# A change to a kernel

A Trainium2 kernel in raw Bass. Each change is traced through the code before it is run; then its result is given, and at the end why.

## The inputs

From the reference program:

~~~python
D_MODEL = 1024
BATCH = 1
SEQ = 512
DEPTH = 1
GRID_W = 64
CTX_LEN = 256
N_HEADS = 16
Q_RANK = 256
KV_RANK = 128
NOPE_DIM = 64
ROPE_DIM = 32
V_DIM = 64
ROPE_THETA = 10000.0
Q_BLOCK = 128
ATTN_SCALE = (NOPE_DIM + ROPE_DIM) ** -0.5
CONV_CH = D_MODEL
CONV_WIDTH = 31
CONV_HALF = CONV_WIDTH // 2
P_HEADS = 8
N_KEYS = 128
N_EXPERTS = N_KEYS * N_KEYS
P_DK = 256
P_TOPK = 16
P_CHUNK = 128
EPS = 1e-6
OFF_Q = 0
OFF_KV = Q_RANK
OFF_CONV = Q_RANK + KV_RANK + ROPE_DIM
OFF_GATE = OFF_CONV + 2 * CONV_CH
N_IN = OFF_GATE + 2 * D_MODEL
DEPTH_2 = 2
N_MIXERS = 2
N_A = (DEPTH_2 + 1) // 2
N_B = DEPTH_2 // 2
A_HEADS = 16
A_QK_DIM = 64
A_V_DIM = 64
A_KV_RANK = 256
IDX_HEADS = 8
IDX_DIM = 64
TOPK_MAX = 256
A_SPLITS = [A_HEADS * A_QK_DIM,
            A_HEADS * A_QK_DIM + A_KV_RANK,
            A_HEADS * A_QK_DIM + A_KV_RANK + IDX_HEADS * IDX_DIM,
            A_HEADS * A_QK_DIM + A_KV_RANK + IDX_HEADS * IDX_DIM + IDX_DIM]
A_IN = A_SPLITS[-1] + IDX_HEADS
def setup_inputs(seed=0):
    out = dict(first_inputs(seed))
    for name, value in second_inputs(seed + 1).items():
        if name != "x":
            out[name + "_2"] = value
    return out
def setup_inputs(seed=0):
    import zlib
    import numpy as np
    out = dict(_drawn_inputs(seed))
    spreads = {}
    factors = {'ctx': 3.555,
     'norm1_g': 5.769,
     'q_norm_g': 8.0,
     'kv_norm_g': 8.0,
     'conv_b': 6.969,
     'conv_ln_g': 5.741,
     'conv_ln_b': 8.0,
     'ada_b_2': 3.517,
     'a_kv_norm_2': 8.0,
     'b_subln_2': 8.0}
    for name, (base, spread) in spreads.items():
        noise = np.random.default_rng([zlib.crc32(name.encode()), seed]).standard_normal(out[name].shape)
        drawn = base * np.exp(spread * noise) if base else spread * noise
        out[name] = __import__('jax').numpy.asarray(drawn.astype(out[name].dtype))
    for name, factor in factors.items():
        out[name] = (out[name] * factor).astype(out[name].dtype)
    return out
~~~

## The kernel

This version passes the check below. Parts that the changes do not touch are left out, as marked.

~~~python
from contextlib import ExitStack
import numpy as np
import concourse.bass as bass
from concourse import mybir
F32 = mybir.dt.float32
F32R = mybir.dt.float32r
U32 = mybir.dt.uint32
ACT = mybir.ActivationFunctionType
ALU = mybir.AluOpType
AX = mybir.AxisListType
P = 128
D = 1024
KC = D // P
T = 512
TC = 256
TB = T // P
KEYS = T + TC
HEADS = 16
PAIRS = HEADS // 2
NOPE, ROPE, VD = 64, 32, 64
QK = NOPE + ROPE
CONV_W = 31
HALF_W = CONV_W // 2
PEER_H, TOPK, NK = 8, 16, 128
MEET_G = 10
MEETS = 24
IDX_H = 8
SEL = 128
FF = 4096
EPS1, EPS2 = 1e-6, 1e-5
NEG = -1e30
LOWEST = -3.0e38
TAKEN = -1.0e38
SCALE1 = float(QK) ** -0.5
SCALE2 = 64.0 ** -0.5
IW_SCALE = float(IDX_H) ** -0.5 * 64.0 ** -0.5
ALPHA = 4.0 ** 0.25
LAM_INIT = 0.8 - 0.6 * float(np.exp(-0.3))
BUCKETS = 32
GRID_W = 64
RING = 4
AHEAD = 3
R_IN = 0
R_CONV = 1
R_GATE = R_CONV + 4
R_MLA = R_GATE + 4
R_WO = R_MLA + 2
R_PW = R_WO + 2
R_OUT = R_PW + 2
R_PQ = R_OUT + 2
R_UP = R_PQ + 10
R_G = R_UP + 4
R_UV = R_G + 8
R_DSA_IN = R_UV + 46
R_DSA = R_DSA_IN + 2
R_AWO = R_DSA + 4
R_MLP1 = R_AWO + 2
R_DIFF = R_MLP1 + 16
R_BWO = R_DIFF + 6
R_MLP2 = R_BWO + 2
ROUNDS = R_MLP2 + 16
CHUNK_ROUNDS = NK // RING
EARLY = 18
LATE = CHUNK_ROUNDS - EARLY
MOD_UP = 16
MODX_N = 32 + 96
MBLK = 8
MBLKS = MODX_N // MBLK
# ... lines 69 to 76 left out
PACK = _at
BIAS_Z = 640
def down_round(q):
    if q < 2 * LATE:
        return q // 2 if q % 2 == 0 else EARLY + q // 2
    return q - LATE
SAVED_AT = [q for q in range(CHUNK_ROUNDS) if down_round(q) < EARLY]
def build(nc, w_all, w_mods, w_modc, x_t, ctx_t, pack, trig, sub_keys, rel_bias, bias_hot, b_lambda, out):
    gates_dram = nc.dram_tensor("gates_scratch", [16, P, T], F32).ap()
    peer_gate_dram = nc.dram_tensor("peer_gate_scratch", [16, P, P * 32], F32).ap()
    act_dram = nc.dram_tensor("act_scratch", [EARLY, P, RING, T], F32).ap()
    bias_row_dram = nc.dram_tensor("bias_row_scratch", [HEADS, P, BIAS_Z], F32)
    bias_rows = bias_row_dram.ap()
    with ExitStack() as ctx:
        def sem(name):
            return ctx.enter_context(nc.semaphore(name))
        base = (nc.sbuf_base + 127) // 128 * 128
        def at(kb, name, shape, dt=F32):
            return nc.alloc_sbuf_tensor_at(name, shape, dt, offset=base + int(kb * 1024))
# ... lines 96 to 100 left out
        X = at(56, "X", [P, KC, T])
        RH = at(72, "RH", [P, KC, T], F32R)
        RL = at(88, "RL", [P, KC, T], F32R)
# ... lines 104 to 111 left out
        MOD = at(123.5, "MOD", [P, MOD_UP, 2])
        MODX = at(123.625, "MODX", [P, MODX_N])
# ... lines 114 to 122 left out
        iota = at(125, "iota", [P, P])
        S = 125.5
        ypad = at(S, "ypad", [P, KC, T + 2 * HALF_W])
        KT = [at(S + 17 + 3 * m, f"KT{m}", [P, KEYS]) for m in range(2)]
        CQH = at(S + 23, "CQH", [P, 2, T], F32R)
        CQL = at(S + 27, "CQL", [P, 2, T], F32R)
        CKH = at(S + 31, "CKH", [P, KEYS], F32R)
        CKL = at(S + 34, "CKL", [P, KEYS], F32R)
        trig_sb = at(S + 37, "trig_sb", [P, T])
        CX = at(S + 39, "CX", [P, KC, TC])
        CH = at(S + 47, "CH", [P, KC, TC], F32R)
        CL = at(S + 55, "CL", [P, KC, TC], F32R)
# ... lines 135 to 137 left out
        QT = [at(S + 39 + 2 * m, f"QT{m}", [P, T]) for m in range(2)]
        VT = at(S + 43, "VT", [P, KEYS])
        Vk = at(S + 46, "Vk", [P, 6, P])
        Pm = [at(S + kb, f"Pm{j}", [P, KEYS]) for j, kb in enumerate((49, 52, 67))]
        PT = at(S + 55, "PT", [P, 6, T])
        Mg = at(S + 17, "Mg", [P, KC, T])
        gate_sb = at(S + 33, "gate_sb", [P, KC, T])
        VH = at(S + 49, "VH", [P, KC, T], F32R)
        VL = at(S + 65, "VL", [P, KC, T], F32R)
        SK = at(S, "SK", [P, 16, P])
# ... lines 148 to 154 left out
        top_f = [at(S + 27 + m / 4, f"top_f{m}", [P, TB, TOPK]) for m in range(2)]
        best = at(S + 27.5, "best", [P, TB, TOPK])
        best_i = at(S + 27.75, "best_i", [P, TB, TOPK], U32)
        half_i = [at(S + 28 + m / 4, f"half_i{m}", [P, TB, TOPK], U32) for m in range(2)]
        half_f = [at(S + 28.5 + m / 4, f"half_f{m}", [P, TB, TOPK]) for m in range(2)]
        zsum = at(S + 29, "zsum", [P, TB * PEER_H])
        zmax = at(S + 29.25, "zmax", [P, TB * PEER_H])
        E = [at(S + 76 + 2 * m, f"E{m}", [P, TB, PEER_H, TOPK]) for m in range(3)]
        mod_sum = [at(S + 74 + 4 * j, f"mod_sum{j}", [P, MBLK * P]) for j in range(2)]
        sc_sb = [at(S + 32 + 2 * g, f"sc_sb{g}", [P, TB, NK]) for g in range(16)]
        act_out = [at(104 + 2 * c, f"act_out{c}", [P, T]) for c in range(RING)]
        act_in = [at(104 + 8 * j, f"act_in{j}", [P, RING, T]) for j in range(2)]
        Gs = [at(S + 16 * j, f"Gs{j}", [P, P, 32]) for j in range(2)]
        A1 = [at(S + 54 + 4 * j, f"A1_{j}", [P, 8, P]) for j in range(2)]
        B1 = [at(S + 62 + 4 * j, f"B1_{j}", [P, 8, P]) for j in range(2)]
        ET = [at(S + 70 + 2 * m, f"ET{m}", [P, T]) for m in range(3)]
        Y = at(S, "Y", [P, KC, T])
        GL = [at(S + 16 + 8 * j, f"GL{j}", [P, 16, P]) for j in range(2)]
        WH = [at(S + 32 + 8 * j, f"WH{j}", [P, RING, T], F32R) for j in range(2)]
        WL = [at(S + 48 + 8 * j, f"WL{j}", [P, RING, T], F32R) for j in range(2)]
        ge = [at(S + 64 + 2 * j, f"ge{j}", [P, T]) for j in range(RING)]
        wf = [at(S + 72 + 2 * j, f"wf{j}", [P, T]) for j in range(2)]
        KVH = at(S, "KVH", [P, 2, T], F32R)
        KVL = at(S + 4, "KVL", [P, 2, T], F32R)
        M = [None] + [at(S + 8 + 2 * b, f"M{b + 1}", [P, T]) for b in range(3)]
        kvT = at(S + 14, "kvT", [P, 2, T])
        iqT = at(S + 18, "iqT", [P, 4, T])
        ikT = at(S + 26, "ikT", [P, T])
        iwT = at(S + 28, "iwT", [P, T])
        IW = at(S + 30, "IW", [P, TB, IDX_H])
        top8 = at(S + 30.25, "top8", [P, 4, 8])
# ... lines 186 to 198 left out
        OH = at(S + 46, "OH", [P, KC, T], F32R)
        OL = at(S + 62, "OL", [P, KC, T], F32R)
        HH = at(S, "HH", [P, 16, T], F32R)
        HL = at(S + 32, "HL", [P, 16, T], F32R)
        Y2 = at(S + 64, "Y2", [P, KC, T])
        ps = ctx.enter_context(nc.psum_tensor("ps", [P, 8, T], F32))
        psf = ps[:].rearrange("p b t -> p (b t)")
        def bank(b, n=T):
            return psf[:, b * T:b * T + n]
        def col(name, k=0, n=1):
            c = _cols[name] + k
            return pk[:, c:c + n]
# ... lines 211 to 225 left out
        in_evac_a, in_evac_d = sem("in_evac_a"), sem("in_evac_d")
        sig_done, glu_done = sem("sig_done"), sem("glu_done")
        gate_free = sem("gate_free")
        gate_out = [sem(f"gate_out{j}") for j in range(2)]
        gen_done, q_evac, k_evac, v_evac, vt_done, v_ready = (
            sem("gen_done"), sem("q_evac"), sem("k_evac"), sem("v_evac"), sem("vt_done"), sem("v_ready"))
        s_done, max_done, exp_done, p_done, tp_done, tp_evac, pv_done, o_hi, o_lo = (
            sem("s_done"), sem("max_done"), sem("exp_done"), sem("p_done"), sem("tp_done"),
            sem("tp_evac"), sem("pv_done"), sem("o_hi"), sem("o_lo"))
        tap_done = sem("tap_done")
        wo_evac, pw_evac, out_evac, m_hi = sem("wo_evac"), sem("pw_evac"), sem("out_evac"), sem("m_hi")
        gate_in = sem("gate_in")
        q_ready, sc_done, sc_evac = sem("q_ready"), sem("sc_done"), sem("sc_evac")
        z_ready, z_exp = sem("z_ready"), sem("z_exp")
        e_tp, hot_done, g_mm, g_evac = sem("e_tp"), sem("hot_done"), sem("g_mm"), sem("g_evac")
        g_out = [sem(f"g_out{j}") for j in range(2)]
        gl_in = [sem(f"gl_in{j}") for j in range(2)]
        up_free = sem("up_free")
        act_saved = [sem(f"act_saved{x}") for x in range(2)]
        act_back = [sem(f"act_back{j}") for j in range(2)]
        w_done, wh_done, wl_done, acc_mm, acc_done = (
            sem("w_done"), sem("wh_done"), sem("wl_done"), sem("acc_mm"), sem("acc_done"))
        ix_evac, iw_tp, ix_mm, ix_relu, ix_add = (
            sem("ix_evac"), sem("iw_tp"), sem("ix_mm"), sem("ix_relu"), sem("ix_add"))
        ix_scored, ix_masked = sem("ix_scored"), sem("ix_masked")
        bias_mm, bias_ev, bias_out = sem("bias_mm"), sem("bias_ev"), sem("bias_out")
        awo_evac, bwo_evac = sem("awo_evac"), sem("bwo_evac")
        lam_in, lam_exp = sem("lam_in"), sem("lam_exp")
        iota_made, keys_in, bias_tables, relb_made = (
            sem("iota_made"), sem("keys_in"), sem("bias_tables"), sem("relb_made"))
        out_done = sem("out_done")
# ... lines 257 to 264 left out
            def __missing__(self, k):
                return 0
        def meet(e, who, tally):
            tally["meet"] += 1
            e.drain().then_inc(met[who], 1)
            for n in met:
                if n != who:
                    e.wait_ge(met[n], tally["meet"])
        def split_hi(act, r, j):
            act.wait_ge(landed[j], 16 * r + 16)
            if not (isinstance(r, int) and r == 0):
                act.wait_ge(unit_done, RING * r + j + 1 - RING)
            nc.scalar.activation(w_hi[j][:], raw[j][:], ACT.Copy).then_inc(hi_done, 1)
        def split_lo(dve, r, j):
            dve.wait_ge(hi_done, RING * r + j + 1)
            nc.vector.tensor_tensor(w_lo[j][:], raw[j][:], w_hi[j][:].bitcast(F32),
                                    ALU.subtract).then_inc(lo_done, 1)
        def ahead(r, j):
            return (r, j + AHEAD) if j + AHEAD < RING else (r + 1, j + AHEAD - RING)
        def hi_ahead(act, r, j):
            split_hi(act, *ahead(r, j))
        def lo_ahead(dve, r, j):
            split_lo(dve, *ahead(r, j))
        def product(slot, weight_tiles, out_ap, rhs_pairs, start=True, stop=True):
            last = None
            n = len(weight_tiles)
            for x, (k, (rh, rl)) in enumerate(zip(weight_tiles, rhs_pairs)):
                nc.tensor.matmul(out_ap, w_hi[slot][:, k, :], rh, start=start and x == 0, stop=False)
                nc.tensor.matmul(out_ap, w_hi[slot][:, k, :], rl, start=False, stop=False)
                last = nc.tensor.matmul(out_ap, w_lo[slot][:, k, :], rh, start=False,
                                        stop=stop and x == n - 1)
            return last
        def slab(h, l, lo=0, n=8):
            return [(h[:, k, :], l[:, k, :]) for k in range(lo, lo + n)]
        def pe_unit(pe, r, j, b, pairs, start=True, stop=True):
            pe.wait_ge(lo_done, RING * r + j + 1)
            return product(j, range(8), bank(b), pairs, start, stop)
        def pe_mod(pe, out_ap, tile):
            for k in range(8):
                mm = nc.tensor.matmul(out_ap, tile[:, k, :], cvec[:, k, 0:2],
                                      start=(k == 0), stop=(k == 7))
            mm.then_inc(mod_used, 1)
        def pe_colsum(pe, n, par, at_col):
            pe.wait_ge(mod_add, n * 8 + 8)
            for x in range(MBLK):
                mm = nc.tensor.matmul(ps[:, 7, bass.ds(at_col + 2 * x, 2)], mod_sum[par][:, x * P:(x + 1) * P],
                                      ones[:, 0:2], start=True, stop=True)
            mm.then_inc(sum_used, 1)
        def act_squares(act, tl, src, n, w, ready=None):
            for k in range(n):
                if ready is not None:
                    ready(k)
                if tl["sq"] >= 2:
                    act.wait_ge(sq_used, tl["sq"] - 1)
                nc.scalar.activation(sq[tl["sq"] % 2][:, 0:w], src(k), ACT.Square).then_inc(sq_done, 1)
                tl["sq"] += 1
        def pe_sums(pe, tl, n, w, b=4):
            if tl["root"]:
                pe.wait_ge(root_done, tl["root"])
            tl["root"] += 1
            for k in range(n):
                pe.wait_ge(sq_done, tl["sq"] + 1)
                nc.tensor.matmul(bank(b, w), ones[:], sq[tl["sq"] % 2][:, 0:w], start=(k == 0),
                                 stop=(k == n - 1)).then_inc(sq_used, 1)
                tl["sq"] += 1
        def act_root(act, tl, n, w, e, b=4):
            act.wait_ge(sq_used, tl["sq"])
            if tl["root"]:
                act.wait_ge(rinv_done, tl["root"])
            nc.scalar.activation(root[:, 0:w], bank(b, w), ACT.Sqrt, bias=eps[:, e:e + 1],
                                 scale=1.0 / (n * P)).then_inc(root_done, 1)
            tl["root"] += 1
        def dve_rinv(dve, tl, w):
            tl["root"] += 1
            dve.wait_ge(root_done, tl["root"])
            nc.vector.reciprocal(rinv[:, 0:w], root[:, 0:w]).then_inc(rinv_done, 1)
            dve.drain()
        def dve_scaled(dve, tl, src, n, w, hi=None, lo=None):
            def low(k):
                dve.wait_ge(norm_f, tl["f"] + k + 1)
                nc.vector.tensor_tensor(lo(k), f_sb[(tl["f"] + k) % 2][:, 0:w], hi(k).bitcast(F32),
                                        ALU.subtract).then_inc(norm_lo, 1)
# ... lines 347 to 359 left out
        def act_affine(act, tl, n, w, func, a, b, hi=None, dst=None):
            for k in range(n):
                g = tl["f"]
                act.wait_ge(norm_t, tl["t"] + 1)
                if hi is not None:
# ... lines 365 to 367 left out
                    nc.scalar.activation(f_sb[g % 2][:, 0:w], t_sb[g % 2][:, 0:w], func, bias=b(k),
                                         scale=a(k)).then_inc(norm_f, 1)
                    tl["lo"] += 1
                else:
                    nc.scalar.activation(dst(k), t_sb[g % 2][:, 0:w], func, bias=b(k),
                                         scale=a(k)).then_inc(norm_f, 1)
                tl["f"] += 1
                tl["t"] += 1
        def pe_means(pe, tl, src):
            for k in range(KC):
                pe_mean(pe, tl, src, k)
        def pe_mean(pe, tl, src, k, made=False):
            if made:
                tl["made"] += 1
                pe.wait_ge(x_made, tl["made"])
            mm = nc.tensor.matmul(bank(5), ones[:], src(k), start=(k == 0), stop=(k == KC - 1))
            if k == KC - 1:
                mm.then_inc(sums_done, 1)
                tl["mean"] += 1
        def dve_centre(dve, tl, src):
            tl["mean"] += 1
            dve.wait_ge(sums_done, tl["mean"])
            nc.vector.tensor_scalar(rinv[:], bank(5), 1.0 / D, None, ALU.mult)
            dve.drain()
            for k in range(KC):
                nc.vector.tensor_tensor(src(k), src(k), rinv[:], ALU.subtract).then_inc(centred, 1)
            dve.drain()
        def act_centred(act, tl):
            def ready(k):
                tl["cen"] += 1
                act.wait_ge(centred, tl["cen"])
            return ready
# ... lines 400 to 402 left out
        def pe_dense8(pe, r0, evac, pairs, tl=None):
            for n in range(8):
                if n >= 4:
                    pe.wait_ge(evac, n - 3)
                pe_unit(pe, r0 + n // 4, n % 4, n % 4, pairs).then_inc(unit_done, 1)
                if tl is not None and n >= 2:
                    pe_mean(pe, tl, xk, n - 2, made=True)
            if tl is not None:
                pe_mean(pe, tl, xk, 6, made=True)
                pe_mean(pe, tl, xk, 7, made=True)
        @block.sync
        def _(sp):
            def weights(r, j):
                sp.wait_ge(lo_done, RING * r + j + 1 - RING)
                sp.dma_start(raw[j][:].rearrange("p a b -> p (a b)"),
                             w_all[r * RING + j]).then_inc(landed[j], 16)
# ... lines 419 to 509 left out
        def order(a):
            return [(m, b) for m in range(2) for b in range(TB)] if a == 0 else \
                   [(m, b) for b in range(TB) for m in range(2)]
        def act_residual_norm(act, tl, r0, layer, which):
            for n in range(8):
                hi_ahead(act, r0 + n // 4, n % 4)
            act_post(act, tl, layer, which)
# ... lines 517 to 530 left out
        def act_attention(act, tl, a):
# ... lines 532 to 534 left out
            with act.Fori(0, PAIRS // body) as i:
                for pp in range(body):
# ... lines 537 to 551 left out
                    if a == 1:
                        act.wait_ge(unit_done, rnd(3))
                        sc.activation(q2[:], bank(7), ACT.Copy, scale=SCALE2).then_inc(A["q_ev"], 1)
                    act.wait_ge(A["vt"], p + 1)
                    act.wait_ge(A["pv"], (2, 1)[a] * p)
                    sc.activation(v2[:].rearrange("p c k -> p (c k)"), bank(4), ACT.Copy).then_inc(A["vr"], 1)
                    turns = (8, 4)[a]
                    def turned(x):
                        b = x % 4
                        act.wait_ge(A["tp"], turns * p + x + 1)
                        if b == 0:
                            act.wait_ge(A["pv"], (2, 1)[a] * p + x // 4)
                        sc.activation(PT2[:, 0:b + 1, b * P:(b + 1) * P],
                                      bank(4 + x % 2, (b + 1) * P).rearrange("p (c k) -> p c k", k=P),
                                      ACT.Copy).then_inc(A["te"], 1)
                    for n, (m, b) in enumerate(tiles):
                        w = (b + 1) * P
# ... lines 569 to 584 left out
                    if a == 0:
                        sc.activation(OH[:, p, :], bank(6), ACT.Copy).then_inc(A["oh"], 1)
                    else:
                        sc.activation(sq[0][:], bank(6), ACT.Square).then_inc(A["osq"], 1)
                        act.wait_ge(A["oss"], p + 1)
                        sc.activation(root[:], bank(7), ACT.Sqrt, bias=eps[:, 1:2],
                                      scale=1.0 / P).then_inc(A["rt"], 1)
                        act.wait_ge(A["oh"], p + 1)
                        act.wait_ge(A["ol"], p)
                        sc.activation(OH[:, p, :], t_sb[0][:], ACT.Copy, scale=lam[:, 5:6])
                        sc.activation(f_sb[0][:], t_sb[0][:], ACT.Copy, scale=lam[:, 5:6]).then_inc(A["ort"], 1)
        def act_mlp(act, tl, a, r0):
            sc, L = nc.scalar, mlp[a]
            act.drain().then_inc(L["free"], RING)
            with act.Fori(0, 2) as i:
                for n in range(16):
# ... lines 601 to 605 left out
                    act.wait_ge(L["sq"], 16 * i + n + 1)
                    sc.activation(HH[:, n, :], f_sb[n % 2][:], ACT.Copy).then_inc(L["hh"], 1)
                for n in range(16):
                    hi_ahead(act, r0 + i * 8 + 4 + n // 4, n % 4)
        @block.scalar
        def _(act):
# ... lines 612 to 630 left out
            for j in range(RING):
                hi_ahead(act, R_IN, j)
                if j < 2:
                    act.wait_ge(unit_done, j + 1)
                    sc.activation(cqT[:, j, :], bank(j), ACT.Copy).then_inc(in_evac_a, 1)
            with act.Fori(0, 4) as i:
                for j in range(RING):
# ... lines 638 to 664 left out
            def keys_values(i, pp):
                p = i * 4 + pp
                act.wait_ge(gen_done, 4 * p + 1)
                act.wait_ge(s_done, 8 * p)
                sc.activation(KT[0][0:NOPE, :], psf[0:NOPE, 0:KEYS], ACT.Copy)
                sc.activation(KT[1][0:NOPE, :], psf[NOPE:P, 0:KEYS], ACT.Copy).then_inc(k_evac, 1)
                act.wait_ge(gen_done, 4 * p + 2)
                act.wait_ge(vt_done, p)
                sc.activation(VT[:], bank(2, KEYS), ACT.Copy).then_inc(v_evac, 1)
            with act.Fori(0, 2) as i:
                for pp in range(4):
# ... lines 676 to 681 left out
                    sc.activation(Vk[:].rearrange("p c k -> p (c k)"), bank(4, KEYS),
                                  ACT.Copy).then_inc(v_ready, 1)
                    def turned(n):
                        act.wait_ge(tp_done, 8 * p + n + 1)
                        if n == 0 or n == 4:
                            act.wait_ge(pv_done, 2 * p + n // 4)
                        sc.activation(PT[:, :, (n % 4) * P:(n % 4 + 1) * P],
                                      bank(4, KEYS).rearrange("p (c k) -> p c k", c=6),
                                      ACT.Copy).then_inc(tp_evac, 1)
                    for n in range(8):
                        act.wait_ge(max_done, 8 * p + n + 1)
# ... lines 693 to 702 left out
                    act.wait_ge(pv_done, 2 * p + 2)
                    sc.activation(RH[:, p, :], bank(6), ACT.Copy).then_inc(o_hi, 1)
            meet(act, "act", tl)
            act.dma_start(gate_sb[:], gates_dram[0:8].rearrange("k p t -> p k t")).then_inc(gate_in, 16)
# ... lines 707 to 715 left out
            for n in range(8):
                hi_ahead(act, R_PW + n // 4, n % 4)
                act.wait_ge(pw_evac, n + 1)
                sc.activation(RH[:, n, :], Mg[:, n, :], ACT.Copy).then_inc(m_hi, 1)
            meet(act, "act", tl)
            for n in range(8):
# ... lines 722 to 728 left out
            act.dma_start(SK[:], sub_keys).then_inc(keys_in, 16)
            def scores_out(g):
                act.wait_ge(sc_done, g + 1)
                sc.activation(sc_sb[g][:].rearrange("p b k -> p (b k)"), bank(6 + g % 2),
                              ACT.Copy).then_inc(sc_evac, 1)
            def queries_out(i, r):
                for j in range(RING):
                    g = RING * i + j
                    hi_ahead(act, r, j)
                    act.wait_ge(unit_done, RING * r + j + 1)
                    if g >= 2:
                        act.wait_ge(sc_done, g - 1)
                    sc.activation(qs[g % 2][:], bank(4 + g % 2), ACT.Copy).then_inc(q_ready, 1)
                    if g:
                        scores_out(g - 1)
            def act_early(r, n, c):
                hi_ahead(act, r, c)
                act.wait_ge(unit_done, RING * r + c + 1)
                act.wait_ge(act_saved[c % 2], 32 * n + 16 * (c // 2))
                sc.activation(act_out[c][:], bank(c), ACT.Gelu).then_inc(up_free, 1)
                act.wait_ge(up_free, RING * n + c + 1 + RING)
                act.dma_start(act_dram[n, :, c, :], act_out[c][:]).then_inc(act_saved[c % 2], 16)
            act.drain().then_inc(up_free, RING)
            queries_out(0, R_PQ)
            for i in range(1, 4):
                r = R_PQ + 3 * i - 2
                queries_out(i, r)
                for x in range(2):
                    for c in range(RING):
                        act_early(r + 1 + x, 2 * i - 2 + x, c)
            for x in range(4):
                for c in range(RING):
                    act_early(R_UP + x, 6 + x, c)
                    if x == 0 and c == 0:
                        scores_out(15)
            act.wait_ge(z_ready, 1)
            ev = E[2][:].rearrange("p a b c -> p (a b c)")
            sc.activation(ev, ev, ACT.Exp).then_inc(z_exp, 1)
            meet(act, "act", tl)
            for m in range(3):
                act.wait_ge(e_tp, m + 1)
                sc.activation(ET[m][:], bank(4 + m), ACT.Copy)
            act.drain().then_inc(e_tp, 1)
            with act.Fori(0, 8) as i:
                for b in range(2):
                    act.wait_ge(g_out[b], 16 * i)
                    for s in range(8):
                        act.wait_ge(g_mm, 16 * i + 8 * b + s + 3)
                        sc.activation(Gs[b][:, :, 4 * s:4 * s + 4],
                                      bank(4 + s % 4).rearrange("p (t e) -> p e t", t=4),
                                      ACT.Copy).then_inc(g_evac, 1)
                        if s % 4 == 3:
                            act_early(i + R_G, i + 10, 2 * b + s // 4)
            for x in range(2):
                act.wait_ge(act_saved[x], 32 * EARLY)
            meet(act, "act", tl)
            def act_gelus(r, n):
                for c in range(RING):
                    act.wait_ge(unit_done, RING * r + c + 1)
                    sc.activation(ge[c][:], bank(c), ACT.Gelu).then_inc(up_free, 1)
            def act_w(q, par, c):
                act.wait_ge(w_done, RING * q + c + 1)
                sc.activation(WH[par][:, c, :], wf[c % 2][:], ACT.Copy).then_inc(wh_done, 1)
            def act_up(r, weighed):
                for c in range(RING):
                    hi_ahead(act, r, c)
                    act_w(*weighed[c])
            def act_down(r, first, second):
                split_hi(act, r, 3)
                for at in first:
                    act_w(*at)
                split_hi(act, r + 1, 0)
                split_hi(act, r + 1, 1)
                for at in second:
                    act_w(*at)
                split_hi(act, r + 1, 2)
# ... lines 805 to 834 left out
            for n in range(8):
# ... lines 836 to 838 left out
                if dst is not None:
                    sc.activation(dst, bank(n), ACT.Copy).then_inc(ix_evac, 1)
                else:
                    sc.activation(iwT[0:IDX_H, :], psf[0:IDX_H, n * T:(n + 1) * T], ACT.Copy,
                                  scale=IW_SCALE).then_inc(ix_evac, 1)
            act.drain()
            act_squares(act, tl, lambda k: kvT[:, k, :], 2, T)
# ... lines 846 to 848 left out
            act.wait_ge(bias_mm, 1)
            sc.activation(brow[:], psf[0:HEADS, 6 * T:6 * T + BIAS_Z], ACT.Copy).then_inc(bias_ev, 1)
            act.wait_ge(bias_ev, 1)
            act.dma_start(bias_rows, brow[:].unsqueeze(1).to_broadcast([HEADS, P, BIAS_Z])).then_inc(bias_out, 16)
            meet(act, "act", tl)
            for b in range(1, TB):
# ... lines 855 to 867 left out
            act_post(act, tl, 0, 1)
            act.dma_start(lb_sb[:], bass.AP(b_lambda.tensor, 0, [[0, P], [1, 256]])).then_inc(lam_in, 16)
            act.wait_ge(lam_exp, 1)
            sc.activation(lam[:, 2:4], lam[:, 0:2], ACT.Exp).then_inc(lam_exp, 1)
# ... lines 872 to 882 left out
                def splits(b):
                    for k in range(k0 + b * (k1 - k0) // breaks, k0 + (b + 1) * (k1 - k0) // breaks):
                        lo_ahead(dve, r + k // RING, k % RING)
# ... lines 886 to 1104 left out
        def _(dve):
# ... lines 1106 to 1139 left out
            def taps(c, lo, hi):
                for t in range(lo, min(hi, CONV_W)):
# ... lines 1142 to 1150 left out
                    else:
                        dve.wait_ge(tap_done, 32 * c + t - 1)
                        ins = v.scalar_tensor_tensor(acc[:], y, w, acc[:], ALU.mult, ALU.add)
                    ins.then_inc(tap_done, 1)
            def store_conv(c):
                dve.wait_ge(tap_done, 32 * c + CONV_W)
                v.tensor_tensor(ypad[:, c, 0:T], f_sb[0][:], f_sb[1][:], ALU.add).then_inc(tap_done, 1)
# ... lines 1158 to 1191 left out
            with dve.Fori(0, 2) as i:
                for pp in range(4):
                    p = i * 4 + pp
                    lo_ahead(dve, R_MLA + i, pp)
                    def queries(m):
                        dve.wait_ge(gen_done, 4 * p + 3 + m)
                        v.tensor_scalar(QT[m][0:NOPE], ps[0:NOPE, 7, :], SCALE1, None, ALU.mult)
                        v.scalar_tensor_tensor(t_sb[0][NOPE:QK], ps[NOPE:QK, 7, :], SCALE1,
                                               trig_sb[NOPE:QK], ALU.mult, ALU.mult)
                        v.scalar_tensor_tensor(t_sb[1][NOPE:QK], ps[QK:P, 7, :], SCALE1,
                                               trig_sb[QK:P], ALU.mult, ALU.mult)
                        dve.drain()
                        v.tensor_tensor(QT[m][NOPE:QK], t_sb[0][NOPE:QK], t_sb[1][NOPE:QK],
                                        ALU.add).then_inc(q_evac, 1)
                    def normalised(n):
                        dve.wait_ge(exp_done, 8 * p + n + 1)
                        v.reciprocal(rrow[:, n % 2:n % 2 + 1], psum_row[:, n % 2:n % 2 + 1])
                        dve.drain()
                        v.tensor_scalar(Pm[n % 3][:], Pm[n % 3][:], rrow[:, n % 2:n % 2 + 1], None,
                                        ALU.mult).then_inc(p_done, 1)
                    def low_part(p):
                        dve.wait_ge(o_hi, p + 1)
                        v.tensor_tensor(RL[:, p, :], bank(6), RH[:, p, :].bitcast(F32),
                                        ALU.subtract).then_inc(o_lo, 1)
# ... lines 1216 to 1220 left out
                    for n in range(8):
                        dve.wait_ge(s_done, 8 * p + n + 1)
                        v.tensor_reduce(nmax[:, n % 2:n % 2 + 1], bank(2 * (n % 2), KEYS), AX.X, ALU.max,
                                        negate=True).then_inc(max_done, 1)
                        if n:
                            normalised(n - 1)
# ... lines 1227 to 1259 left out
                lo_ahead(dve, R_OUT + n // 4, n % 4)
                dve.wait_ge(unit_done, RING * R_OUT + n + 1)
                v.scalar_tensor_tensor(X[:, n, :], bank(n % 4), MODX[:, n:n + 1], X[:, n, :],
                                       ALU.mult, ALU.add).then_inc(out_evac, 1)
            v.scalar_tensor_tensor(gain[:, :, 0], MODX[:, 16:24], 1.0, col("norm2_g", 0, 8), ALU.add, ALU.mult)
            meet(dve, "dve", tl)
            dve_rinv(dve, tl, T)
            dve_scaled(dve, tl, xk, KC, T, rhk, rlk)
            meet(dve, "dve", tl)
            dve_retrieve(dve, tl)
            meet(dve, "dve", tl)
            dve.wait_ge(e_tp, 4)
            iob = iota[:].unsqueeze(1).to_broadcast([P, 8, P])
            with dve.Fori(0, 8) as i:
                for s in range(8):
                    dve.wait_ge(g_mm, 16 * i + 2 * s)
                    for x in range(8):
                        t = 8 * s + x
                        v.tensor_scalar(A1[s % 2][:, x, :], iota[:], ET[0][:, bass.ds(i * 64 + t, 1)],
                                        ET[2][:, bass.ds(i * 64 + t, 1)], ALU.is_equal, ALU.mult)
                    e2 = ET[1][:, bass.ds(i * 64 + 8 * s, 8)].unsqueeze(2).to_broadcast([P, 8, P])
                    v.tensor_tensor(B1[s % 2][:], e2, iob, ALU.is_equal).then_inc(hot_done, 1)
                    if s % 2:
                        lo_ahead(dve, i + R_G, s // 2)
            meet(dve, "dve", tl)
            def weigh(q, par, c, back=None, loaded=0):
                dve.wait_ge(gl_in[par], 16 * loaded)
                if not (isinstance(q, int) and RING * q + c < 2):
                    dve.wait_ge(wl_done, RING * q + c - 1)
                if back is None:
                    act_tile = ge[c][:]
                else:
                    act_tile = act_in[back % 2][:, c, :]
                gl = GL[par][:, :, 32 * c:32 * c + 32]
                v.tensor_tensor(wf[c % 2][:].rearrange("p (b t) -> p b t", b=16),
                                act_tile.rearrange("p (b t) -> p b t", b=16), gl,
                                ALU.mult).then_inc(w_done, 1)
            def weigh_fresh(q, c, m):
                dve.wait_ge(up_free, RING * (m + EARLY) + c + 1 + RING)
                weigh(q, 1, c, None, m + 1)
            def weigh_saved(q, par, c, slot, back, loaded):
                dve.wait_ge(act_back[slot], 16 * back)
                weigh(q, par, c, slot, loaded)
            def weigh_low(q, par, c):
                dve.wait_ge(wh_done, RING * q + c + 1)
                v.tensor_tensor(WL[par][:, c, :], wf[c % 2][:], WH[par][:, c, :].bitcast(F32),
                                ALU.subtract).then_inc(wl_done, 1)
            def summed(q, x):
                d = x % 8
                dve.wait_ge(acc_mm, 16 * q + x + 1)
                dve.wait_ge(acc_done, 16 * q + (x // 8) * (d + 1))
                v.tensor_tensor(Y[:, d, :], Y[:, d, :], bank(4 + d % 4), ALU.add).then_inc(acc_done, 1)
# ... lines 1312 to 1320 left out
            def down_first(r, q):
                split_lo(dve, r, 3)
                summed(q, 0)
                summed(q, 1)
            def down_next(r, q):
                for x in range(5, 8):
                    summed(q, x)
                split_lo(dve, r + 1, 0)
                split_lo(dve, r + 1, 1)
                summed(q, 8)
                summed(q, 9)
            def down_last(r, q):
                for x in range(13, 16):
                    summed(q, x)
                split_lo(dve, r + 1, 2)
            def down_fresh(r, q, m, c):
                weigh_fresh(2 * m + 1, c, m)
                summed(q, 2 if c < 2 else 10)
                weigh_fresh(2 * m + 1, c + 1, m)
                summed(q, 3 if c < 2 else 11)
                weigh_low(2 * m + 1, 1, c)
                summed(q, 4 if c < 2 else 12)
                weigh_low(2 * m + 1, 1, c + 1)
            def down_saved(q, x, q2, par, c, slot, back, loaded):
                weigh_saved(q2, par, c, slot, back, loaded)
                summed(q, x)
                weigh_saved(q2, par, c + 1, slot, back, loaded)
                summed(q, x + 1)
                weigh_low(q2, par, c)
                summed(q, x + 2)
                weigh_low(q2, par, c + 1)
            def down_plain(q, x):
                for y in range(3):
                    summed(q, x + y)
# ... lines 1355 to 1491 left out
        def pe_post(pe, tl, layer, which):
            meet(pe, "pe", tl)
            if which == 1:
                for k in range(KC):
                    pe_mean(pe, tl, xk, k, made=True)
            pe_sums(pe, tl, KC, T)
            meet(pe, "pe", tl)
# ... lines 1499 to 1504 left out
            def unit(i, pp, x):
                return r0 + i * (units * body // 4) + (units * pp + x) // 4, (units * pp + x) % 4
            def first_units(i, pp):
                p = i * body + pp
                if a == 0:
                    if not (isinstance(p, int) and p == 0):
                        pe.wait_ge(A["q_ev"], p)
                    pe_unit(pe, *unit(i, pp, 0), 7, main).then_inc(unit_done, 1)
                else:
                    for x in range(2):
                        if not (isinstance(p, int) and p == 0):
                            pe.wait_ge(A["mx"], 8 * p - 1 + x)
                        pe_unit(pe, *unit(i, pp, x), 2 * x, main).then_inc(unit_done, 1)
# ... lines 1518 to 1534 left out
                def scores(n):
                    m, b = order(a)[n]
                    if n == 0:
                        pe.wait_ge(A["q_ev"], p + 1)
                        pe.wait_ge(A["k_ev"], p + 1)
                    if n >= 2:
                        pe.wait_ge(A["mx"], 8 * p + n - 1)
                    o, w = 64 * m, (b + 1) * P
                    mm(bank(2 * (n % 2), w), q2[o:o + 64, b * P:(b + 1) * P], k2[o:o + 64, 0:w],
                       start=True, stop=True).then_inc(A["s"], 1)
                def turn(x, src):
                    b = x % 4
                    pe.wait_ge(A["pd"], turns * p + x + 1)
                    if x == 0:
                        pe.wait_ge(A["vr"], p + 1)
                    if x >= 2:
                        pe.wait_ge(A["te"], turns * p + x - 1)
                    for c in range(b + 1):
                        ins = nc.tensor.transpose(bank(4 + x % 2)[:, c * P:(c + 1) * P],
                                                  src[:, c * P:(c + 1) * P], ident[:])
                    ins.then_inc(A["tp"], 1)
                def values(m):
                    pe.wait_ge(A["te"], turns * p + (4 * m + 4 if a == 0 else 4))
                    if m == 0:
                        pe.wait_ge(A["ol"] if a == 0 else A["oh"], p)
                        pe.wait_ge(A["vr"], p + 1)
                    rows = slice(64 * m, 64 * m + 64) if a == 0 else slice(0, P)
                    for c in range(TB):
                        ins = mm(ps[rows, 6, c * P:T], v2[:, c, rows], PT2[:, c, c * P:T],
                                 start=(c == 0), stop=(c == TB - 1))
                    ins.then_inc(A["pv"], 1)
# ... lines 1566 to 1604 left out
        def _(pe):
# ... lines 1606 to 1643 left out
            def generated(i, pp):
                p = i * 4 + pp
                pe.wait_ge(lo_done, RING * (R_MLA + i) + pp + 1)
                for x in range(2):
                    b = 2 * x
                    pe.wait_ge(exp_done, 8 * p - 1 + x if pp else 8 * p)
                    product(pp, (4 + x,), bank(b), [(CKH[:, 0:T], CKL[:, 0:T])])
                    product(pp, (4 + x,), bank(b + 1, TC),
                            [(CKH[:, T:KEYS], CKL[:, T:KEYS])]).then_inc(gen_done, 1)
            def first_queries(i, pp):
                pe.wait_ge(mod_evac, i * 4 + pp)
                product(pp, (0, 1), bank(7), cq).then_inc(gen_done, 1)
            with pe.Fori(0, 2) as i:
                for pp in range(4):
# ... lines 1658 to 1665 left out
                    for c in range(6):
                        ins = nc.tensor.transpose(bank(4, KEYS)[:, c * P:(c + 1) * P],
                                                  VT[:, c * P:(c + 1) * P], ident[:])
                        if c == 0:
                            ins.then_inc(unit_done, 1)
                    ins.then_inc(vt_done, 1)
                    def scores(n):
                        m, b = n // 4, n % 4
# ... lines 1674 to 1682 left out
                        mm(bank(o), q, KT[m][0:QK, 0:T], start=True, stop=True)
                        mm(bank(o + 1, TC), q, KT[m][0:QK, T:KEYS], start=True, stop=True).then_inc(s_done, 1)
                    def turn(n):
                        pe.wait_ge(p_done, 8 * p + n + 1)
                        if n == 0:
                            pe.wait_ge(v_ready, p + 1)
                        else:
                            pe.wait_ge(tp_evac, 8 * p + n)
                        for c in range(6):
                            ins = nc.tensor.transpose(bank(4, KEYS)[:, c * P:(c + 1) * P],
                                                      Pm[n % 3][:, c * P:(c + 1) * P], ident[:])
                        ins.then_inc(tp_done, 1)
                    def values(m):
                        pe.wait_ge(tp_evac, 8 * p + 4 * m + 4)
                        if m == 0:
                            pe.wait_ge(o_lo, p)
                        for c in range(6):
                            ins = mm(ps[VD * m:VD * m + VD, 6, :], Vk[:, c, VD * m:VD * m + VD],
                                     PT[:, c, :], start=(c == 0), stop=(c == 5))
                        ins.then_inc(pv_done, 1)
                    for n in range(8):
                        scores(n)
# ... lines 1705 to 1735 left out
            def scores_of(g):
                pe.wait_ge(q_ready, g + 1)
                if g >= 2:
                    pe.wait_ge(sc_evac, g - 1)
                for b in range(TB):
                    ins = mm(bank(6 + g % 2)[:, b * P:(b + 1) * P], qs[g % 2][:, b * P:(b + 1) * P],
                             SK[:, g, :], start=True, stop=True)
                ins.then_inc(sc_done, 1)
            def queries(i, r):
                for j in range(RING):
                    g = RING * i + j
                    if g >= 2:
                        pe.wait_ge(q_ready, g - 1)
                    pe_unit(pe, r, j, 4 + g % 2, main).then_inc(unit_done, 1)
                    if g:
                        scores_of(g - 1)
            def up_one(r, n, c):
                pe.wait_ge(up_free, RING * n + c + 1)
                pe_unit(pe, r, c, c, main).then_inc(unit_done, 1)
            def up(r, n):
                for c in range(RING):
                    up_one(r, n, c)
            def down(r, par, q):
                for h in range(2):
                    pe.wait_ge(wl_done, RING * q + 2 * h + 2)
                    pe.wait_ge(lo_done, RING * r + 2 * h + 2)
                    for d in range(8):
# ... lines 1763 to 1767 left out
                        for c in (2 * h, 2 * h + 1):
                            ins = product(c, (d,), bank(4 + d % 4), [(WH[par][:, c, :], WL[par][:, c, :])],
                                          start=(c == 2 * h), stop=(c == 2 * h + 1))
                        ins.then_inc(acc_mm, 1)
                    pe.drain().then_inc(unit_done, 2)
            queries(0, R_PQ)
# ... lines 1774 to 1778 left out
            up_one(R_UP, 6, 0)
            scores_of(15)
            for c in range(1, RING):
                up_one(R_UP, 6, c)
            for x in range(1, 4):
                up(R_UP + x, 6 + x)
            meet(pe, "pe", tl)
            for m in range(3):
                for b in range(TB):
                    ins = nc.tensor.transpose(bank(4 + m)[:, b * P:(b + 1) * P],
                                              E[m][:, b].rearrange("p h k -> p (h k)"), ident[:])
                ins.then_inc(e_tp, 1)
            pe.drain().then_inc(g_mm, 2)
            with pe.Fori(0, 8) as i:
                for s in range(16):
                    pe.wait_ge(hot_done, 8 * i + s // 2 + 1)
                    pe.wait_ge(g_evac, 16 * i + max(s - 3, 0))
                    for x in range(4):
                        k = 4 * (s % 2) + x
                        ins = mm(bank(4 + s % 4)[:, x * P:(x + 1) * P], A1[s // 2 % 2][:, k, :],
                                 B1[s // 2 % 2][:, k, :], start=True, stop=True)
                    ins.then_inc(g_mm, 1)
                    if s % 4 == 3:
                        up_one(i + R_G, i + 10, s // 4)
            meet(pe, "pe", tl)
            up(R_UV, EARLY)
            down(R_UV + 1, 0, 0)
            up(R_UV + 2, EARLY + 1)
            down(R_UV + 3, 1, 1)
            with pe.Fori(1, LATE - 1) as m:
                down(m * 3 + (R_UV + 1), 0, 2 * m)
# ... lines 1810 to 1820 left out
            for b in range(TB):
                ins = nc.tensor.transpose(bank(5)[:, b * IDX_H:(b + 1) * IDX_H],
                                          iwT[0:IDX_H, b * P:(b + 1) * P], ident[0:IDX_H, 0:IDX_H])
            ins.then_inc(iw_tp, 1)
            pe.wait_ge(bias_tables, 32)
            pe.wait_ge(relb_made, 1)
            mm(ps[0:HEADS, 6, :], relb[:], hotz[:, 0:T], start=True, stop=True)
            mm(ps[0:HEADS, 7, 0:BIAS_Z - T], relb[:], hotz[:, T:BIAS_Z], start=True,
               stop=True).then_inc(bias_mm, 1)
            meet(pe, "pe", tl)
            for b in range(1, TB):
                for h in range(IDX_H):
# ... lines 1833 to 1836 left out
                    mm(bank(n % 4, (b + 1) * P), iqT[o:o + 64, h // 2, b * P:(b + 1) * P],
                       ikT[o:o + 64, 0:(b + 1) * P], start=True, stop=True).then_inc(ix_mm, 1)
            meet(pe, "pe", tl)
            pe_attention(pe, tl, 0)
# ... lines 1841 to 1852 left out
def rope_tables():
    rows = T // GRID_W
    r = np.repeat(np.arange(rows), GRID_W)
    c = np.tile(np.arange(GRID_W), rows)
    n = ROPE // 4
    freq = np.float32(10000.0) ** (-np.arange(n, dtype=np.float32) / np.float32(n))
    table = np.zeros((P, T), np.float32)
    for d in range(ROPE):
        ang = (r if d < ROPE // 2 else c).astype(np.float32) * freq[d % n]
        table[NOPE + d] = np.cos(ang)
        table[QK + d] = np.sin(ang) * (-1.0 if d % (2 * n) < n else 1.0)
    return table
def bias_one_hot():
    d = T - 1 - np.arange(BIAS_Z)
    exact = BUCKETS // 2
    n = np.maximum(d, 0)
    large = exact + (np.log(np.maximum(n, 1).astype(np.float32) / np.float32(exact)).astype(np.float32)
                     / np.float32(np.log(128 / exact)) * np.float32(BUCKETS - exact)).astype(np.int32)
    b = np.where(n < exact, n, np.minimum(large, BUCKETS - 1))
    b = np.where(d < 0, BUCKETS, b)
    return (np.arange(BUCKETS + 1)[:, None] == b[None, :]).astype(np.float32)
def kernel(**inputs):
# ... lines 1875 to 1877 left out
    def tiles(w):
        n = w.shape[1] // P
        return w.reshape(8, P, n, P).transpose(2, 1, 0, 3)
    def zeros(*shape):
        return np.zeros(shape, np.float32)
# ... lines 1883 to 1916 left out
    def mlp_units(layer):
        w1, w2 = a["mlp_w1_2"][layer], a["mlp_w2_2"][layer]
        parts = []
        for half in range(2):
            h = slice(half * 2048, (half + 1) * 2048)
            parts.append(tiles(w1[:, h]))
            x = w2[h].reshape(2, 8, P, 8, P)
            parts.append(x.transpose(3, 0, 2, 1, 4).reshape(16, P, 8, P))
        return parts
# ... lines 1926 to 1937 left out
    def cols(v):
        return np.ascontiguousarray(v.reshape(-1, P).T)
# ... lines 1940 to 1957 left out
    aps = [nc.dram_tensor(k, v.shape, F32, kind="ExternalInput").ap() for k, v in arrays.items()]
    out = nc.dram_tensor("out_t", [P, KC, T], F32, kind="ExternalOutput").ap()
# ... lines 1960 to 1964 left out
~~~

## The check

Each version is built for the chip and then run in the instruction-level simulator with its race detector on. The run must end, and the outputs must be finite and agree with the reference within bounds. A version can fail by a data race, a semaphore race, a deadlock, NaN or inf, wrong values, a read of memory that it has not written, or a refusal by the build. The simulator fills memory that was never written with NaN and refuses most reads of bytes that still belong to an earlier tile.

## Change 1, to the kernel above

~~~diff
--- before.py
+++ after.py
@@ -167,6 +167,7 @@
         Gs = [at(S + 16 * j, f"Gs{j}", [P, P, 32]) for j in range(2)]
         A1 = [at(S + 54 + 4 * j, f"A1_{j}", [P, 8, P]) for j in range(2)]
         B1 = [at(S + 62 + 4 * j, f"B1_{j}", [P, 8, P]) for j in range(2)]
+        A0 = [at(S + 32 + 4 * j, f"A0_{j}", [P, 8, P]) for j in range(2)]
         ET = [at(S + 70 + 2 * m, f"ET{m}", [P, T]) for m in range(3)]
         Y = at(S, "Y", [P, KC, T])
         GL = [at(S + 16 + 8 * j, f"GL{j}", [P, 16, P]) for j in range(2)]
@@ -238,6 +239,7 @@
         q_ready, sc_done, sc_evac = sem("q_ready"), sem("sc_done"), sem("sc_evac")
         z_ready, z_exp = sem("z_ready"), sem("z_exp")
         e_tp, hot_done, g_mm, g_evac = sem("e_tp"), sem("hot_done"), sem("g_mm"), sem("g_evac")
+        a_scaled = sem("a_scaled")
         g_out = [sem(f"g_out{j}") for j in range(2)]
         gl_in = [sem(f"gl_in{j}") for j in range(2)]
         up_free = sem("up_free")
@@ -741,8 +743,9 @@
                     sc.activation(qs[g % 2][:], bank(4 + g % 2), ACT.Copy).then_inc(q_ready, 1)
                     if g:
                         scores_out(g - 1)
-            def act_early(r, n, c):
-                hi_ahead(act, r, c)
+            def act_early(r, n, c, split=True):
+                if split:
+                    hi_ahead(act, r, c)
                 act.wait_ge(unit_done, RING * r + c + 1)
                 act.wait_ge(act_saved[c % 2], 32 * n + 16 * (c // 2))
                 sc.activation(act_out[c][:], bank(c), ACT.Gelu).then_inc(up_free, 1)
@@ -769,7 +772,14 @@
                 act.wait_ge(e_tp, m + 1)
                 sc.activation(ET[m][:], bank(4 + m), ACT.Copy)
             act.drain().then_inc(e_tp, 1)
-            with act.Fori(0, 8) as i:
+            def gates_in(i, k):
+                act.wait_ge(hot_done, 8 * i + k + 1)
+                act.wait_ge(g_mm, 16 * i + 2 * k)
+                for x in range(8):
+                    ins = sc.activation(A1[k % 2][:, x, :], A0[k % 2][:, x, :], ACT.Copy,
+                                        scale=ET[2][:, bass.ds(i * 64 + (8 * k + x), 1)])
+                ins.then_inc(a_scaled, 1)
+            def gate_round(i, batches):
                 for b in range(2):
                     act.wait_ge(g_out[b], 16 * i)
                     for s in range(8):
@@ -777,8 +787,19 @@
                         sc.activation(Gs[b][:, :, 4 * s:4 * s + 4],
                                       bank(4 + s % 4).rearrange("p (t e) -> p e t", t=4),
                                       ACT.Copy).then_inc(g_evac, 1)
+                        if s % 4 == 0:
+                            hi_ahead(act, i + R_G, 2 * b + s // 4)
+                        k = 4 * b + s // 2 + 2
+                        if s % 2 and k < batches:
+                            gates_in(i, k)
                         if s % 4 == 3:
-                            act_early(i + R_G, i + 10, 2 * b + s // 4)
+                            act_early(i + R_G, i + 10, 2 * b + s // 4, False)
+            act.drain().then_inc(a_scaled, 2)
+            for k in range(2):
+                gates_in(0, k)
+            with act.Fori(0, 7) as i:
+                gate_round(i, 10)
+            gate_round(7, 8)
             for x in range(2):
                 act.wait_ge(act_saved[x], 32 * EARLY)
             meet(act, "act", tl)
@@ -1272,11 +1293,10 @@
             iob = iota[:].unsqueeze(1).to_broadcast([P, 8, P])
             with dve.Fori(0, 8) as i:
                 for s in range(8):
+                    dve.wait_ge(a_scaled, 8 * i + s + 1)
+                    e1 = ET[0][:, bass.ds(i * 64 + 8 * s, 8)].unsqueeze(2).to_broadcast([P, 8, P])
+                    v.tensor_tensor(A0[s % 2][:], e1, iob, ALU.is_equal)
                     dve.wait_ge(g_mm, 16 * i + 2 * s)
-                    for x in range(8):
-                        t = 8 * s + x
-                        v.tensor_scalar(A1[s % 2][:, x, :], iota[:], ET[0][:, bass.ds(i * 64 + t, 1)],
-                                        ET[2][:, bass.ds(i * 64 + t, 1)], ALU.is_equal, ALU.mult)
                     e2 = ET[1][:, bass.ds(i * 64 + 8 * s, 8)].unsqueeze(2).to_broadcast([P, 8, P])
                     v.tensor_tensor(B1[s % 2][:], e2, iob, ALU.is_equal).then_inc(hot_done, 1)
                     if s % 2:
@@ -1791,7 +1811,7 @@
             pe.drain().then_inc(g_mm, 2)
             with pe.Fori(0, 8) as i:
                 for s in range(16):
-                    pe.wait_ge(hot_done, 8 * i + s // 2 + 1)
+                    pe.wait_ge(a_scaled, 8 * i + s // 2 + 3)
                     pe.wait_ge(g_evac, 16 * i + max(s - 3, 0))
                     for x in range(4):
                         k = 4 * (s % 2) + x
~~~

### Trace

1. The diff, hunk by hunk.
- `A0`: two [P, 8, P] F32 tiles of 4 KiB at S+32 and S+36.
- `a_scaled`: a new semaphore.
- `act_early` gains `split=True`, which guards `hi_ahead`.
- ACT: `gates_in` multiplies `A0` by `ET[2]` columns into `A1`. `gate_round` wraps the old evacuation loop and moves `hi_ahead` to `s % 4 == 0`. A drain adds 2 to `a_scaled`, batches 0 and 1 go first, then come `Fori(0, 7)` and a static round 7.
- DVE: eight `tensor_scalar` into `A1` become one `is_equal` into `A0`, behind a wait on `a_scaled`.
- PE: the wait on `hot_done` becomes `a_scaled >= 8*i + s//2 + 3`.

2. Does `A0` overlap anything live? It takes S+32 to S+40. `Gs` ends at S+32, `A1` starts at S+54, `B1` runs from S+62 to S+70 and `ET` from S+70 to S+76. `sc_sb[0..3]` share those bytes, but they belong to the retrieval, and ACT, DVE and PE each pass `meet` (drain plus waits) after `dve_retrieve`. `WH[0]` at S+32 is written only after the closing `meet`. That closes overlap among the printed tiles; some lines of the allocation list are left out.

3. Operands. `A0[s % 2][:]` takes `e1` broadcast to [P, 8, P] and `iob`, the form of the `B1` line. The ACT instruction has an SBUF source [P, P], an SBUF destination [P, P] and a [P, 1] pointer scale; the Trainium skill gives ACTIVATE per-partition pointer scales. Indices: `i*64 + 8*k + x` reaches 6*64 + 72 + 7 = 463 in the loop and 7*64 + 56 + 7 = 511 in round 7, inside T = 512. In `gates_in(0, k)` the index is a plain integer. The products are 0 or the gate, the same values the `is_equal`, `mult` pair gave.

4. First writers. `A0` is written by DVE before its batch's `hot_done`, which sits on the later `B1` instruction of the same engine; the Trainium skill calls the VectorE queue strict FIFO. ACT waits `hot_done >= 8*i + k + 1` before reading. `ET[2]` is written by ACT and drained before `gates_in`. DVE reads `ET[0]` after `e_tp >= 4`, which that drain supplies. All reads see written bytes.

5. Reuse of `A0`. Before batch s, DVE waits `a_scaled >= 8*i + s + 1`. The drain gives 2. At i=0, s=0 and s=1 ask for 1 and 2: satisfied. s=2 asks for 3, which is `gates_in(0, 0)` finished, the reader of slot 0. At i=3, s=5: 30 = 2 + 28, so batches 0 to 27 are read; the slot's last reader is batch 27 and the new batch is 29. At i=7, s=7: 64 = 2 + 62, batch 61, slot 1, new batch 63. Exact each time.

6. Reuse of `A1` and `B1`. PE's drain gives `g_mm` 2 and each batch two more. ACT waits `g_mm >= 16*i + 2*k` before writing `A1[k % 2]`: for batch 2 that is 4, or groups 0 and 1, the readers of batch 0. The crossing case k=8 asks 16*i + 16, groups through 13, the end of batch 6 of the round. DVE keeps `g_mm >= 16*i + 2*s` in front of `B1`. Both closed.

7. PE no longer waits `hot_done`; is `B1` ordered? `gates_in` waits for batch k's `hot_done` (on the `B1` write) before its activations, and the last one raises `a_scaled` to 2 + k + 1. PE's group s needs 8*i + s//2 + 3, the same batch. So `B1` follows through ACT. Group 15 of round 7 asks 66 = 2 + 64, the final total. The ET copies from banks 4 to 6 also precede the first PE write, because ACT made them before batch 0's increment.

8. Is `a_scaled` a semaphore race? All its increments come from ACT: the drain's 2, then one per batch in queue order. No threshold can be met by two orders.

9. Deadlock, round 0. ACT: batches 0 and 1 need `hot_done` 1 and 2; DVE posts both before `lo_ahead(r, 0)` at s=1. PE groups 0 to 3 then have `a_scaled` 3 and 4. ACT s=0 waits `g_mm` 3, evacuates, splits (r, 3). That frees DVE's `lo_ahead(r, 0)`. ACT s=1 waits `g_mm` 4, then batch 2 needs `hot_done` 3; DVE s=2 needs `a_scaled` 3 and `g_mm` 4, both there. ACT s=3 has batch 3, `hot_done` 4, posted before `lo_ahead(r, 1)`. Then `act_early` c=0 needs unit (r, 0), whose low part the previous round made. ACT s=4 waits `g_mm` 7, and group 4 needs `a_scaled` 5 (batch 2 done) and `g_evac` 1. It splits (r+1, 0), freeing `lo_ahead(r, 1)`; batch 4 at s=5 then finds `hot_done` 5. No cycle.

10. Round boundary. At b=1, s=5, k=8 needs `hot_done` 8*i + 9. DVE's next-round s=0 sits behind `lo_ahead(r, 3)`, whose high part ACT issued at b=1, s=4. It asks `a_scaled` 8*i + 9 = 2 + 8*i + 7, batch 6 done at b=1, s=1, and `g_mm` 16*i + 16, which ACT itself just waited for. At s=7, k=9 asks `g_mm` 16*i + 18, group 15, also just seen. Round 7 has `batches` = 8 and skips both, so DVE's 64 batches match 2 + 8*7 - 2 + 8 = 64 calls to `gates_in`: 2 + 7*8 + 6.

11. Does the earlier `hi_ahead` meet its waits? (r, 3) at s=0 needs unit (r-1, 3), already awaited by the previous `act_early`. (r+1, 0) at s=4 needs unit (r, 0), awaited at s=3. (r+1, 1) and (r+1, 2) follow the same way. For `landed`, `weights(r+1, 0)` needs only low part (r, 0), made a round earlier. The sync queue's order of weight loads is left out; a load placed behind `g_evac` 8 of its own half could block the split after evacuation 5. No printed line puts it there, and this is the residual risk.

12. Order of use of `unit_done`, `up_free` and `act_saved` is unchanged, since `act_early(..., False)` drops only the split that `gate_round` issues, with the same four slots per round. The counts of `hi_done` stay in slot order (r, 3), (r+1, 0), (r+1, 1), (r+1, 2).

13. Weighing. No printed line leads to a fault. The riskiest new access is PE's read of `B1` without its own `hot_done` wait, closed by `act.wait_ge(hot_done, 8 * i + k + 1)` ahead of `ins.then_inc(a_scaled, 1)`. The remaining doubt is a hang through the unseen weight-load order. The forecast is a pass.

Verdict before the run: it passes the check (chance of passing: 86 in 100).

### Result

The version passed the check. It also gave the right result on a Trainium2 chip.

## Why change 1 passed

A near version deadlocked:

~~~text
DeadlockException: Deadlock detected!
simulate(): machine quiescent with 6 timeline(s) still parked — deadlock:
  Core 0: DVE waits for ACT, ACT waits for DVE.
  The program has branches, so an instruction said to be still to come may never run.
  Core 0: DVE is stuck at I-9645 (TensorTensor, kernel.py:282): hi_done (Sem107) is 127 and must be >= 128. ACT I-3010 (Activation, kernel.py:279) would add 1, but comes 41 instructions after I-2873, where ACT is stuck; 175 more instructions would add to it.
[cut]
~~~

From that version to this one:

~~~diff
--- before.py
+++ after.py
@@ -744,6 +744,7 @@
                     if g:
                         scores_out(g - 1)
-            def act_early(r, n, c):
-                hi_ahead(act, r, c)
+            def act_early(r, n, c, split=True):
+                if split:
+                    hi_ahead(act, r, c)
                 act.wait_ge(unit_done, RING * r + c + 1)
                 act.wait_ge(act_saved[c % 2], 32 * n + 16 * (c // 2))
@@ -787,9 +788,11 @@
                                       bank(4 + s % 4).rearrange("p (t e) -> p e t", t=4),
                                       ACT.Copy).then_inc(g_evac, 1)
+                        if s % 4 == 0:
+                            hi_ahead(act, i + R_G, 2 * b + s // 4)
                         k = 4 * b + s // 2 + 2
                         if s % 2 and k < batches:
                             gates_in(i, k)
                         if s % 4 == 3:
-                            act_early(i + R_G, i + 10, 2 * b + s // 4)
+                            act_early(i + R_G, i + 10, 2 * b + s // 4, False)
             act.drain().then_inc(a_scaled, 2)
             for k in range(2):
~~~

The easiest place to break was the order of ACT's weight split and its new `gates_in` within one round. DVE posts batches 0 and 1, then at s=1 runs `lo_ahead(dve, i + R_G, s // 2)`, which waits for the high part of slot (r, 3). Its batch 2 comes only after that. ACT at s=1 calls `gates_in(i, 2)`, which waits `hot_done >= 8*i + 3`. ACT must therefore have issued that split before that wait.

The line that keeps it right is `hi_ahead(act, i + R_G, 2 * b + s // 4)` under `if s % 4 == 0`. At s=4 it likewise comes before batch 4.

The near version split inside `act_early`, at s=3, two turns after `gates_in(i, 2)`. Its message fits: R_G is 31, so `split_lo(31, 3)` asks `hi_done >= 4*31 + 3 + 1 = 128`, and DVE sees 127. The missing activation, I-3010, lies 41 instructions past I-2873, where ACT is stuck. The message says ACT waits for DVE. In this loop `hot_done` is the semaphore from DVE that ACT waits on, and DVE, stuck after batch 1 of round 0, has raised it to 2. So ACT is held in `gates_in(0, 2)`, which asks for 3.

The rule rests on queue order: the Trainium skill ("TensorE: Matmul & The Clock Gate") states that ScalarE and VectorE queues are strict FIFO, so an ACT wait on DVE must not precede the ACT instruction DVE needs first. The chip run agrees with the pass.

The trace in hindsight. The forecast was right. Step 9 decided it: it walked round 0 and placed the split of (r, 3) before batch 2, which is exactly the order the near version lacks. Step 10 carried the same argument across the round boundary. Step 13 names PE's read of `B1` as the riskiest access, while the near run shows the split's place was the sharper edge; steps 9 and 10 had already closed that. Step 11 rested on left-out sync-queue lines and said so; the pass settles the doubt about weight loads, and step 2's about unprinted tiles, in the simulator, and the correct chip result is consistent with both.

To carry over. When a change makes one engine wait in mid-loop on another that also waits on it, list both queues in order and check that each instruction the other needs is issued before the new wait, in the first trip and across the round boundary.
